# A change to a kernel

A Trainium2 kernel in raw Bass. Each change is traced through the code before it is run; then its result is given, and at the end why.

## The inputs

From the reference program:

~~~python
D_MODEL = 1024
BATCH = 1
SEQ = 256
DEPTH = 2
DEC_BATCH = 8
DEC_SEQ = 8
PAST_LEN = 2048
PAGE_SIZE = 128
BRANCH_WIDTH = D_MODEL // 2
N_BRANCH = 3
LRU_WIDTH = BRANCH_WIDTH
LRU_BLOCKS = 8
LRU_BLOCK = LRU_WIDTH // LRU_BLOCKS
CONV_WIDTH = 4
LRU_C = 8.0
MLA_HEADS = 8
QK_NOPE = 64
QK_ROPE = 32
QK_HEAD = QK_NOPE + QK_ROPE
V_HEAD = BRANCH_WIDTH // MLA_HEADS
Q_LORA = D_MODEL // 4
KV_LORA = D_MODEL // 4
ROPE_THETA = 10000.0
Q_BLOCK = 128
ATTN_SCALE = QK_HEAD ** -0.5
CHUNK = 128
SGU_WIDTH = BRANCH_WIDTH
SGU_GROUPS = 4
SGU_GROUP_DIM = SGU_WIDTH // SGU_GROUPS
D_FF = ((8 * D_MODEL + 3 * 256 - 1) // (3 * 256)) * 256
EPS = 1e-6
NEG_INF = -1e30
OFF_CQ = LRU_WIDTH
OFF_CKV = OFF_CQ + Q_LORA
OFF_KPE = OFF_CKV + KV_LORA
OFF_U = OFF_KPE + QK_ROPE
OFF_V = OFF_U + SGU_WIDTH
OFF_G = OFF_V + SGU_WIDTH
IN_WIDTH = OFF_G + N_BRANCH * D_MODEL
kernel_name = 'hybrid_rglru_mla_chunkmlp_decode_step'
~~~

The reference program's inputs, by name, type and shape:

~~~text
x_prompt: float32 [1, 256, 1024]
x_sample: float32 [8, 8, 1024]
cache_kv_latent: float32 [2, 160, 128, 256]
cache_k_rope: float32 [2, 160, 128, 32]
page_table: int32 [8, 16]
state_rglru_h: float32 [2, 8, 512]
state_rglru_conv: float32 [2, 8, 3, 512]
attn_norm: float32 [2, 1024]
w_in: float32 [2, 1024, 5152]
conv_w: float32 [2, 4, 512]
conv_b: float32 [2, 512]
lru_gate_a_w: float32 [2, 8, 64, 64]
lru_gate_a_b: float32 [2, 8, 64]
lru_gate_x_w: float32 [2, 8, 64, 64]
lru_gate_x_b: float32 [2, 8, 64]
lru_lambda: float32 [2, 512]
q_a_norm: float32 [2, 256]
w_uq: float32 [2, 256, 768]
kv_a_norm: float32 [2, 256]
w_ukv: float32 [2, 256, 1024]
q_nope_norm: float32 [2, 64]
q_rope_norm: float32 [2, 32]
k_nope_norm: float32 [2, 64]
k_rope_norm: float32 [2, 32]
sgu_ln_g: float32 [2, 512]
sgu_ln_b: float32 [2, 512]
sgu_w: float32 [2, 4, 128, 128]
sgu_b: float32 [2, 4, 128]
w_branch: float32 [2, 3, 512, 1024]
w_out: float32 [2, 1024, 1024]
ffn_norm: float32 [2, 1024]
w_gate: float32 [2, 1024, 2816]
w_up: float32 [2, 1024, 2816]
w_down: float32 [2, 2816, 1024]
~~~

## The kernel

This version passes the check below. Parts that the changes do not touch are left out, as marked.

~~~python
from contextlib import ExitStack
import numpy as np
import concourse.bass as bass
from concourse import mybir
DEPTH, D, SEQ, NB, NT = 2, 1024, 256, 8, 8
TS = NB * NT
T = SEQ + TS
KT = D // 128
H, DN, DR, DV = 8, 64, 32, 64
HT = H * NT
KVL = 256
PAGE, NPG, PAST, NPHYS = 128, 16, 2048, 160
NF = 2816 // 128
UNIT = 1024
SLOTS = 3
N_A, N_D, N_E, N_F, N_G = 19, 36, 8, 2 * NF, NF
UNITS = N_A + N_D + N_E + N_F + N_G
U_D, U_E, U_F, U_G = N_A, N_A + N_D, N_A + N_D + N_E, N_A + N_D + N_E + N_F
assert UNITS % SLOTS == 0
EPS = 1e-6
SCALE = float((DN + DR) ** -0.5)
GELU_C = float(np.sqrt(2.0 / np.pi))
ROW = KVL + 2
CHUNK = 2
NCH = NPG // CHUNK
TBUF = 4
MASKED = -1e30
RROWS, RRAW, PHALF = 4, 8, 8
ROUND = 18
MERGE = (0, 2, 1)
def _columns(parts):
    at, n = {}, 0
    for name, width in parts:
        at[name] = (n, n + width)
        n += width
    return at, n
VEC, NVEC = _columns((("attn_g", 8), ("ffn_g", 8), ("conv_w", 16), ("conv_b", 4), ("ba", 4), ("bx", 4),
                      ("lam", 4), ("qa_g", 2), ("kva_g", 2), ("qn_g", 1), ("kn_g", 1), ("qr_g", 1),
# ... lines 39 to 45 stand in the diff
    ctx = ExitStack()
    def sb(name, shape, dt=f32, on=None):
        return (on or ctx).enter_context(nc.sbuf_tensor(name, shape, dt))
    x = sb("x", [128, KT, T])
    h_hi, h_lo = sb("h_hi", [128, KT, T], f32r), sb("h_lo", [128, KT, T], f32r)
    raw = sb("raw", [128, SLOTS, UNIT])
    w_hi, w_lo = sb("w_hi", [128, SLOTS, UNIT], f32r), sb("w_lo", [128, SLOTS, UNIT], f32r)
    const = sb("const", [128, NCONST])
    ones = sb("ones", [128, 128])
    vec = sb("vec", [128, NVEC])
    rb = sb("rb", [128, T])
    small = sb("small", [128, 48])
    hlast = sb("hlast", [128, 4, 1 + NB])
    convn = sb("convn", [128, 4, 1 + NB, 3])
    table = sb("table", [1, NB * NPG], i32)
    y0_hi, y0_lo = sb("y0_hi", [128, 4, T], f32r), sb("y0_lo", [128, 4, T], f32r)
    under_y2 = ExitStack()
    v_tokens = sb("v_tokens", [128, 3, 4 * 128], on=under_y2)
    under_y2.close()
    y2_hi, y2_lo = sb("y2_hi", [128, 4, T], f32r), sb("y2_lo", [128, 4, T], f32r)
    st1 = ExitStack()
    va = sb("va", [128, 4, T], on=st1)
    ua = sb("ua", [128, 4, T], on=st1)
    xpp = sb("xpp", [128, 4, 3 + SEQ], on=st1)
    xps = sb("xps", [128, 4, NB, 3 + NT], on=st1)
    xc = sb("xc", [128, 4, T], on=st1)
# ... lines 72 to 75 left out
    y1_hi, y1_lo = sb("y1_hi", [128, 4, T], f32r), sb("y1_lo", [128, 4, T], f32r)
# ... lines 77 to 83 left out
    wv = sb("wv", [128, 2, H * DV], on=st)
    st2 = ExitStack()
    before_scores = ExitStack()
    ksq = sb("ksq", [128, 4, T], on=before_scores)
    before_scores.close()
    sp_ = sb("sp_", [128, 3, 384], on=st2)
    pst = sb("pst", [128, 3, 8], on=st2)
    beside_scores = sb("beside_scores", [128, 4 * T - 3 * 384 - 24], on=st2)
    kpe = sb("kpe", [128, T], on=st2)
    lat = sb("lat", [128, 2, T], on=st2)
    lat_hi, lat_lo = sb("lat_hi", [128, 2, T], f32r, on=st2), sb("lat_lo", [128, 2, T], f32r, on=st2)
    qn = sb("qn", [128, 4, T], on=st2)
    qpe = sb("qpe", [128, 2, T], on=st2)
    st3 = ExitStack()
    tmp8 = sb("tmp8", [128, KT, T], on=st3)
    cq = sb("cq", [128, 2, T], on=st3)
    cq_hi, cq_lo = sb("cq_hi", [128, 2, T], f32r, on=st3), sb("cq_lo", [128, 2, T], f32r, on=st3)
    rt = sb("rt", [128, 2, T], on=st3)
    wgate = sb("wgate", [128, 2, 4, 128], on=st3)
    ge = sb("ge", [128, 4, T], on=st3)
    wsp = sb("wsp", [128, 4, 128], on=st3)
    wss = sb("wss", [TS, 4, TS], on=st3)
    sbias = sb("sbias", [128, 4, T], on=st3)
    wk_raw = sb("wk_raw", [128, 2, 2, 256], on=st3)
    wkT = sb("wkT", [128, 4, 256], on=st3)
# ... lines 109 to 119 stand in the diff
    olatT = sb("olatT", [128, 2, H, TS], on=st4)
    olat = sb("olat", [128, KVL + 2], on=st4)
    m1 = sb("m1", [128, HT], on=st4)
    snp = sb("snp", [TS, HT], on=st4)
    mx = sb("mx", [HT, 1 + HT + 2], on=st4)
    linv = sb("linv", [128, 2], on=st4)
    beside_kpe = sb("beside_kpe", [128, 121], on=st4)
    under_merge = ExitStack()
    th = sb("th", [128, 12, T], on=under_merge)
    acc = sb("acc", [128, 4, T], on=under_merge)
    under_merge.close()
    tpage = sb("tpage", [128, TBUF, CHUNK, 384], on=st4)
    lt_hi = sb("lt_hi", [128, 2, CHUNK, 384], f32r, on=st4)
    ksqp = sb("ksqp", [128, 2, 512], on=st4)
    sraw = sb("sraw", [128, 2, NPG, HT], on=st4)
    kss = sb("kss", [128, 2, NPG, H], on=st4)
    mxh = sb("mxh", [128, NPG // 2, HT], on=st4)
    prob = sb("prob", [128, NPG, HT], on=st4)
    p_hl = sb("p_hl", [128, PHALF, 2 * HT], f32r, on=st4)
    rrow = sb("rrow", [128, RRAW, KVL], on=st4)
    beside_rows = sb("beside_rows", [128, 768], on=st4)
    lt_lo = sb("lt_lo", [128, 2, CHUNK, 256], f32r, on=st4)
    r_hi, r_lo = sb("r_hi", [128, RROWS, ROW], f32r, on=st4), sb("r_lo", [128, RROWS, KVL], f32r, on=st4)
    st4.close()
    st.close()
# ... lines 145 to 151 left out
    PS = ctx.enter_context(nc.psum_tensor("PS", [128, 8, 512], f32))
# ... lines 153 to 167 left out
        def at(self, l, n):
            return l * self.per_layer + (n + self.credit)
# ... lines 170 to 180 left out
    bank_free = [Signal(f"bank_free{b}", BANK_USES[b], credit=1) for b in range(8)]
# ... lines 182 to 215 left out
    gth = Signal("gelu_tanh", 2)
    gelu = Signal("gelu_ready", 2)
# ... lines 218 to 228 left out
    sgu_y = Signal("sgu_gated", 1)
    y2h = Signal("y2_hi_ready", 1)
    y2_ready = Signal("y2_ready", 1)
# ... lines 232 to 238 left out
    wk_ready = Signal("wk_split", 1)
# ... lines 240 to 256 left out
    ps_mm = Signal("prompt_scores", H)
    ps_max = Signal("prompt_max", H)
    ps_exp = Signal("prompt_exp", H)
    ps_prob = Signal("prompt_prob", H)
    ps_tr = Signal("prompt_prob_transposed", H)
    ps_pT = Signal("prompt_probT", H)
    ps_pv = Signal("prompt_pv", H)
    y1h = Signal("y1_hi_prompt", 4)
    y1p = Signal("y1_prompt", 4)
# ... lines 266 to 340 left out
    def _(sp):
        sp.dma_start(raw[:, 0, :], ins["stream"][0]).then_inc(raw_in[0].sem, 16)
        for i in range(2):
            sp.dma_start(x[:, 4 * i:4 * i + 4, :], ins["xT"][:, 4 * i:4 * i + 4, :]).then_inc(x_moved[i].sem, 16)
        for s in range(1, SLOTS):
            sp.dma_start(raw[:, s, :], ins["stream"][s]).then_inc(raw_in[s].sem, 16)
        sp.dma_start(const[:], ins["consts"]).then_inc(consts_in.sem, 16)
        sp.dma_start(table[:], ins["page_table"]).then_inc(consts_in.sem, 16)
        def stream(l, first, groups):
            with sp.Fori(0, groups) as g:
                for s in range(SLOTS):
                    sp.wait_ge(lo_done.sem, l * UNITS + (g * SLOTS + (first * SLOTS + s + 1)))
                    sp.dma_start(raw[:, s, :], ins["stream"][bass.ds(l * UNITS + (g * SLOTS + (first * SLOTS + s + SLOTS)), 1)].rearrange(
# ... lines 354 to 358 left out
        def load_tpages(l, b, c, of):
            at = of[CHUNK * c:CHUNK * c + CHUNK]
            if not (isinstance(b, int) and b == 0 and c < TBUF):
                sp.wait_ge(pt_lo.sem, pt_lo.at(l, b * NCH + (c + 1 - TBUF)))
                sp.wait_ge(pt_rope.sem, pt_rope.at(l, b * NCH + (c + 1 - TBUF)))
            for i in range(CHUNK):
                sp.dma_start(tpage[:, c % TBUF, i, :],
                             ins["tcache"][bass.ds(l * NPHYS + at[i], 1)].rearrange("o p n -> p (o n)")
                             ).then_inc(tpage_in[c % TBUF].sem, 16)
        def load_rows(l, q, m, of):
            at = of[2 * m:2 * m + 2]
            if not (isinstance(q, int) and q == 0 and m < 4):
                sp.wait_ge(rows_split.sem, rows_split.at(l, q * (NPG // 2) + (m - 3)))
            for i in range(2):
                sp.dma_start(rrow[:, (2 * m + i) % RRAW, :],
                             ins["rcache"][bass.ds(l * NPHYS + at[i], 1)].rearrange("o p n -> p (o n)")
                             ).then_inc(rows_in[m % 4].sem, 16)
        def sequence(l, b):
            of = pages_at(b)
            for c in range(NCH):
                load_tpages(l, b, c, of)
                if c == 0:
                    if not (isinstance(b, int) and b < 3):
                        load_rows(l, b - 3, 7, pages_at(b - 3))
                    if not (isinstance(b, int) and b < 2):
                        older = pages_at(b - 2)
                elif not (isinstance(b, int) and b < 2):
                    load_rows(l, b - 2, c - 1, older)
        def weights(l, u):
            sp.wait_ge(lo_done.sem, l * UNITS + (u - SLOTS + 1))
            sp.dma_start(raw[:, u % SLOTS, :], ins["stream"][bass.ds(l * UNITS + u, 1)].rearrange(
                "o p n -> p (o n)")).then_inc(raw_in[u % SLOTS].sem, 16)
        def layer(l, groups):
            stream(l, 0, 6)
# ... lines 393 to 402 stand in the diff
            weights(l, U_D + 3)
            weights(l, U_D + 4)
            with sp.Fori(0, (NB - 4) // 2) as i:
                sequence(l, 2 * i + 3)
                sequence(l, 2 * i + 4)
            sequence(l, NB - 1)
            q, u = NB - 2, U_D + 5
            load_rows(l, q - 1, 7, pages_at(q - 1))
            of, last = pages_at(q), pages_at(q + 1)
            for m in range(5):
                load_rows(l, q, m, of)
            weights(l, u)
            load_rows(l, q, 5, of)
            weights(l, u + 1)
            weights(l, u + 2)
            load_rows(l, q, 6, of)
            load_rows(l, q, 7, of)
            weights(l, u + 3)
            load_rows(l, q + 1, 0, last)
            load_rows(l, q + 1, 1, last)
            weights(l, u + 4)
            load_rows(l, q + 1, 2, last)
            load_rows(l, q + 1, 3, last)
            weights(l, u + 5)
            weights(l, u + 6)
# ... lines 428 to 434 left out
        sp.wait_ge(consts_in.sem, 32)
        with sp.Fori(0, DEPTH - 1) as l:
            layer(l, UNITS // SLOTS - 7)
        layer(DEPTH - 1, UNITS // SLOTS - 8)
        sp.wait_ge(x_ready.sem, (DEPTH * 2 + 1) * KT)
        sp.dma_start(outs["yT"], x[:]).then_inc(x_moved[0].sem, 16)
        sp.wait_ge(x_moved[0].sem, 32)
        sp.wait_ge(out_sent.sem, DEPTH * out_sent.per_layer)
    @block.gpsimd
    def _(pool):
        nc.gpsimd.memset(ones[:], 1.0).then_inc(consts_set.sem, 1)
        with pool.Fori(0, DEPTH) as l:
# ... lines 447 to 465 left out
            def gelu_argument(n, src):
                pool.wait_ge(gsq.sem, gsq.at(l, n + 1))
                pool.sem_inc(waits_passed, 1)
                nc.gpsimd.tensor_scalar(ge[:], ge[:], 0.044715, 1.0, ALU.mult, ALU.add)
                pool.drain()
                nc.gpsimd.tensor_tensor(ge[:], ge[:], src[:], ALU.mult).then_inc(garg.sem, 1)
            gelu_argument(0, va)
# ... lines 473 to 478 left out
            nc.gpsimd.tensor_tensor(comb_lo[:, :, :, 32:288], wk_raw[:], f(comb_hi[:, :, :, 32:288]), ALU.subtract).then_inc(wk_ready.sem, 1)
# ... lines 480 to 502 left out
            gelu_argument(1, ua)
            pool.wait_ge(vln.sem, vln.at(l, 1))
            pool.sem_inc(waits_passed, 1)
            pool.dma_start(outs["vrows"][bass.ds(l, 1)].rearrange("o p k t -> p (o k) t"), va[:, :, SEQ:T]).then_inc(out_sent.sem, 16)
            pool.wait_ge(sn_copied.sem, sn_copied.at(l, 1))
            pool.sem_inc(waits_passed, 1)
            pat = [[8, NB], [0, H], [1, NT]]
# ... lines 510 to 512 left out
            nc.gpsimd.affine_select(out=snew[:], in_=snew[:], compare_op=ALU.is_ge, fill=MASKED, base=0,
                                                pattern=[[-8, NB], [0, H], [0, NT]], channel_multiplier=1).then_inc(sn_ready.sem, 1)
# ... lines 515 to 567 left out
            pool.wait_ge(y1p.sem, y1p.at(l, 4))
# ... lines 569 to 585 left out
    def _(pe):
# ... lines 587 to 620 left out
        def project(l):
# ... lines 622 to 666 left out
            pe.wait_ge(gelu.sem, gelu.at(l, 1))
            grouped(PS[:, 1, 0:T], ones[:], [va[:, j, :] for j in range(4)]).then_inc(mean_mm.sem, 1)
# ... lines 669 to 677 left out
            grouped(PS[:, 6, 0:T], ones[:], [ge[:, j, :] for j in range(4)]).then_inc(var_mm.sem, 1)
            pe.wait_ge(wk_ready.sem, wk_ready.at(l, 1))
# ... lines 680 to 691 left out
            for k, b in ((0, 6), (1, 3)):
                pe.wait_ge(bank_free[b].sem, banks.take(l, b))
                for j in range(4):
                    last = mm(PS[:, b, 128 * j:128 * j + 128], wkT[:, j, 128 * k:128 * k + 128],
                              qz[:, 2 * j:2 * j + 2, SEQ:T], start=True, stop=True)
# ... lines 697 to 701 left out
        def spatial_and_attention_inputs(l):
            def v_transposed(c, b):
# ... lines 704 to 706 left out
                for g in range(4):
                    last = nc.tensor.transpose(PS[0:n, b, 128 * g:128 * g + 128], va[:, g, 128 * c:128 * c + n], cst("ident"))
# ... lines 709 to 716 left out
            for hh in range(4):
                last = mm(PS[:, 6, 128 * hh:128 * hh + 128], cst("sel")[:, 128 * hh:128 * hh + 128],
                          qpe[:, :, SEQ:T], start=True, stop=True)
# ... lines 720 to 722 left out
            for k in range(2):
                last = nc.tensor.transpose(PS[0:TS, 7, 128 * k:128 * k + 128], lat[:, k, SEQ:T], cst("ident"))
# ... lines 725 to 734 left out
                last.then_inc(vp_mm.sem, 1)
            pe.wait_ge(kT_ready.sem, kT_ready.at(l, 1))
            pe.wait_ge(bank_free[2].sem, banks.take(l, 2))
            pe.wait_ge(qpz_ready.sem, qpz_ready.at(l, 1))
            mm(PS[0:TS, 2, :], kpe[:, SEQ:T], qpz[:, :, SEQ:T], start=True, stop=False)
            for j in range(4):
                last = mm(PS[0:TS, 2, 128 * j:128 * j + 128], kT[:, j, SEQ:T], qz[:, 2 * j:2 * j + 2, SEQ:T],
                          start=False, stop=j == 3)
            last.then_inc(sn_mm.sem, 1)
        def spatial(l):
            pe.wait_ge(sgu_w.sem, sgu_w.at(l, 1))
            for g in range(4):
                pe.wait_ge(bank_free[4 + g].sem, banks.take(l, 4 + g))
                for c in range(2):
                    pe.wait_ge(vT.sem, vT.at(l, c + 1))
                    mm(PS[:, 4 + g, 128 * c:128 * c + 128], v_tokens[:, c, 128 * g:128 * g + 128], wsp[:, g, :], start=True, stop=True)
                pe.wait_ge(vT.sem, vT.at(l, 3))
                mm(PS[:, 4 + g, SEQ:T], v_tokens[0:TS, 2, 128 * g:128 * g + 128], wss[:, g, :], start=True, stop=True).then_inc(sgu_mm.sem, 1)
        def prompt_attention(l):
            def scores(h):
                b = h % 2
                pe.wait_ge(bank_free[b].sem, banks.take(l, b))
                for qt, c0, n in ((0, 0, 128), (1, 128, 256)):
                    t = slice(128 * qt, 128 * qt + 128)
                    mm(PS[:, b, c0:c0 + n], qz[:, h, t], kT[:, h // 2, 0:n], start=True, stop=False)
# ... lines 760 to 766 stand in the diff
                o = PS[64 * (h % 2):64 * (h % 2) + 64, ob, :]
                mm(o[:, 0:256], vp[:, 0, 64 * h:64 * h + 64], pT[:, h % 2, 0:256], start=True, stop=False)
                mm(o[:, 128:256], vp[:, 1, 64 * h:64 * h + 64], pT[:, h % 2, 256:384], start=False, stop=True).then_inc(ps_pv.sem, 1)
            scores(0)
            scores(1)
            spatial(l)
            pe.wait_ge(vp_ready.sem, vp_ready.at(l, 2))
            for h in range(H):
                if h + 2 < H:
                    scores(h + 2)
                b = 2 + h % 2
                pe.wait_ge(ps_prob.sem, ps_prob.at(l, h + 1))
                pe.wait_ge(bank_free[b].sem, banks.take(l, b))
                for i in range(3):
                    last = nc.tensor.transpose(PS[:, b, 128 * i:128 * i + 128], sp_[:, h % 3, 128 * i:128 * i + 128], cst("ident"))
                last.then_inc(ps_tr.sem, 1)
                if h:
                    values(h - 1)
            values(H - 1)
        def rotary_bank(p, par):
            return 4 + par if p < NPG // 2 else 6
        def keys(l, b, p, par):
            s, t, i = p % 2, p // CHUNK % 2, p % CHUNK
            if i == 0:
                pe.wait_ge(pt_lo.sem, pt_lo.at(l, b * NCH + (p // CHUNK + 1)))
# ... lines 792 to 890 left out
        def pages_end_and_first_round(l):
# ... lines 892 to 927 left out
            pe.wait_ge(y2_ready.sem, y2_ready.at(l, 1))
# ... lines 929 to 938 left out
        y_tiles = [(y0_hi, y0_lo), (y1_hi, y1_lo), (y2_hi, y2_lo)]
# ... lines 940 to 1003 left out
        assert banks.base == BANK_USES, banks.base
    @block.scalar
    def _(act):
        def A(out, in_, func, **kw):
            return nc.scalar.activation(out, in_, func, **kw)
        def release(b):
            act.drain().then_inc(bank_free[b].sem, 1)
        def split(l, c, i=0, step=0):
# ... lines 1012 to 1014 left out
            A(w_hi[:, s, :], raw[:, s, :], ACT.Copy).then_inc(hi_done.sem, 1)
# ... lines 1016 to 1019 left out
        def norm(l, n, tmp):
# ... lines 1021 to 1027 left out
            release(4)
            if n == 0:
                split(l, 1)
            for j in range(4):
                act.wait_ge(ht_ready.sem, ht_ready.at(l, 4 * n + j + 1))
                A(h_hi[:, 2 * j:2 * j + 2, :], tmp[:, 2 * j:2 * j + 2, :], ACT.Copy).then_inc(hh_ready.sem, 1)
# ... lines 1034 to 1036 left out
        def evac(l, u, bank, dst, sq):
            act.wait_ge(unit_done.sem, unit_done.at(l, u + 1))
            A(dst, PS[:, bank, 0:T], ACT.Copy)
# ... lines 1040 to 1042 left out
            release(bank)
# ... lines 1044 to 1047 left out
        def conv_rows(l, u, bank):
            j = u - 2
            act.wait_ge(unit_done.sem, unit_done.at(l, u + 1))
            A(xpp[:, j, 3:], PS[:, bank, 0:SEQ], ACT.Copy)
            A(xps[:, j, :, 3:], PS[:, bank, SEQ:T].rearrange("p (b t) -> p b t", b=NB), ACT.Copy)
            act.drain().then_inc(a_copied.sem, 1)
            release(bank)
        def project(l):
# ... lines 1056 to 1064 left out
            release(5)
# ... lines 1066 to 1070 left out
            A(cq_hi[:], cq[:], ACT.Copy).then_inc(chi.sem, 1)
# ... lines 1072 to 1080 left out
            evac(l, 9, 1, va[:, 0, :], None)
# ... lines 1082 to 1084 left out
            release(6)
            release(7)
# ... lines 1087 to 1089 left out
            evac(l, 10, 2, va[:, 1, :], None)
            act.wait_ge(cscaled.sem, cscaled.at(l, 2))
            A(lat_hi[:], lat[:], ACT.Copy).then_inc(chi.sem, 1)
            split(l, 13)
            evac(l, 11, 3, va[:, 2, :], None)
            split(l, 14)
            evac(l, 12, 0, va[:, 3, :], None)
            A(ge[:], va[:], ACT.Square).then_inc(gsq.sem, 1)
            act.wait_ge(params.sem, params.at(l, 1))
            for j in range(4):
                for g, dst, hb in ((0, tr, S_HBA), (1, ti, S_HBX)):
# ... lines 1101 to 1103 left out
                    release(b)
            split(l, 15)
            for m, bank in ((0, 1), (1, 2), (2, 3), (3, 0)):
# ... lines 1107 to 1110 left out
                A(qn[:, m, :], PS[:, bank, 0:T], ACT.Copy)
                A(tmp8[:, 4 + m, :], PS[:, bank, 0:T], ACT.Square)
                act.drain().then_inc(uq_copied.sem, 1)
                release(bank)
            split(l, 16)
            for m, bank in ((0, 1), (1, 2)):
# ... lines 1117 to 1120 left out
                A(qpe[:, m, :], PS[:, bank, 0:T], ACT.Copy)
                A(tmp8[:, m, :], PS[:, bank, 0:T], ACT.Square)
                act.drain().then_inc(uq_copied.sem, 1)
                release(bank)
            act.wait_ge(garg.sem, garg.at(l, 1))
            A(ge[:], ge[:], ACT.Tanh, scale=GELU_C).then_inc(gth.sem, 1)
# ... lines 1127 to 1132 left out
            evac(l, 15, 3, ua[:, 0, :], None)
            act.wait_ge(qstat.sem, qstat.at(l, 1))
            log_mean(tmp8[:, 4:8, :], PS[:, 4:8, 0:T], DN)
            for b in range(4, 8):
                release(b)
            act.wait_ge(lru_gated.sem, lru_gated.at(l, 1))
            act.wait_ge(lru_clamped.sem, lru_clamped.at(l, 1))
            act.wait_ge(gelu.sem, gelu.at(l, 1))
            A(ge[:], mu[:], ACT.Ln, bias=ones[:, 0:1])
# ... lines 1142 to 1144 left out
            evac(l, 16, 0, ua[:, 1, :], None)
# ... lines 1146 to 1149 left out
            A(ge[:], va[:], ACT.Square).then_inc(varsq.sem, 1)
            evac(l, 17, 2, ua[:, 2, :], None)
            act.wait_ge(qstat.sem, qstat.at(l, 2))
            log_mean(tmp8[:, 0:2, :], PS[:, 4:6, 0:T], DR)
            release(4)
            release(5)
            act.wait_ge(var_mm.sem, var_mm.at(l, 1))
            log_mean(rb[:], PS[:, 6, 0:T], 512, scale=0.25)
            release(6)
            root(tmp8[:, 0:2, :]).then_inc(qrs.sem, 1)
            root(rb[:]).then_inc(sgu_rs.sem, 1)
            evac(l, 18, 3, ua[:, 3, :], None)
        def spatial_and_attention_inputs(l):
            act.wait_ge(lru_h.sem, lru_h.at(l, 1))
            A(y0_hi[:], ti[:], ACT.Copy).then_inc(y0h.sem, 1)
            act.wait_ge(qn_ready.sem, qn_ready.at(l, 1))
            for j, b in enumerate((0, 1, 2, 7)):
                act.wait_ge(kT_mm.sem, kT_mm.at(l, j + 1))
                A(kT[:, j, :], PS[:, b, 0:T], ACT.Copy)
                A(ksq[:, j, :], PS[:, b, 0:T], ACT.Square)
                act.drain().then_inc(kT_copied.sem, 1)
                release(b)
            A(ge[:], ua[:], ACT.Square).then_inc(gsq.sem, 1)
            def v_copied(c, b):
                n = 128 if c < 2 else TS
                act.wait_ge(vT_mm.sem, vT_mm.at(l, c + 1))
                A(v_tokens[0:n, c, :], PS[0:n, b, :], ACT.Copy).then_inc(vT.sem, 1)
                release(b)
            act.wait_ge(sgu_scaled.sem, sgu_scaled.at(l, 1))
            for j in range(4):
                last = A(va[:, j, :], va[:, j, :], ACT.Identity, scale=sm(S_HLN, j), bias=v("ln_b", j))
# ... lines 1181 to 1183 left out
            for b in range(4):
                release(b)
            root(ksq[:]).then_inc(krs.sem, 1)
            v_copied(0, 4)
            v_copied(1, 5)
            v_copied(2, 3)
            act.wait_ge(y0_ready.sem, y0_ready.at(l, 1))
            act.wait_ge(sel_mm.sem, sel_mm.at(l, 1))
            for jt in range(2):
                last = A(q128[:, :, 32 * jt:32 * jt + 32].rearrange("p b (h t) -> p h b t", h=4),
                         PS[:, 6, :].rearrange("p (h j b t) -> p h j b t", h=4, j=2, b=NB)[:, :, jt], ACT.Copy)
            last.then_inc(q128_hi.sem, 1)
            act.wait_ge(latT_mm.sem, latT_mm.at(l, 1))
            A(latnew[:, 0:KVL], PS[0:TS, 7, 0:KVL], ACT.Copy)
            A(latnew[:, KVL:], ones[0:TS, 0:2], ACT.Copy)
            release(7)
            for c in range(2):
                act.wait_ge(vp_mm.sem, vp_mm.at(l, c + 1))
                A(vp[:, c, :], PS[:, c, :], ACT.Copy).then_inc(vp_ready.sem, 1)
                release(c)
            act.drain().then_inc(latnew_ready.sem, 1)
            act.wait_ge(garg.sem, garg.at(l, 2))
            A(ge[:], ge[:], ACT.Tanh, scale=GELU_C).then_inc(gth.sem, 1)
        def prompt_attention(l):
            def exps(h):
                s, cols = h % 3, pst[:, h % 3, :]
                act.wait_ge(ps_max.sem, ps_max.at(l, h + 1))
                A(sp_[:, s, 0:128], sp_[:, s, 0:128], ACT.Exp, scale=SCALE, bias=cols[:, 2:3], accum_out=cols[:, 4:5])
                A(sp_[:, s, 128:384], sp_[:, s, 128:384], ACT.Exp, scale=SCALE, bias=cols[:, 3:4], accum_out=cols[:, 5:6])
# ... lines 1213 to 1228 stand in the diff
                act.wait_ge(ps_tr.sem, ps_tr.at(l, h + 1))
                if h >= 2:
# ... lines 1231 to 1238 stand in the diff
            A(lt_hi[:, c % 2], tpage[:, c % TBUF], ACT.Copy).then_inc(pt_hi.sem, 1)
        def seq_log(l, b, par):
            act.wait_ge(pk_ss.sem, pk_ss.at(l, b * NPG + NPG))
            A(kss[:, par], kss[:, par], ACT.Ln, scale=1.0 / DN, bias=eps_t)
        def seq_rs(l, b, par):
            act.drain()
            A(kss[:, par], kss[:, par], ACT.Exp, scale=-0.5).then_inc(s_rs.sem, 1)
        def page_rows_hi(l, q, m):
            act.wait_ge(rows_in[m % 4].sem, rows_in[m % 4].at(l, rows_pair(q, m)))
            if not (isinstance(q, int) and q == 0 and m < 2):
                act.wait_ge(pv_mm.sem, pv_mm.at(l, q * NPG + (2 * m - 2)))
            at, src = slice(2 * (m % 2), 2 * (m % 2) + 2), slice(2 * (m % 4), 2 * (m % 4) + 2)
            A(r_hi[:, at, 0:KVL], rrow[:, src, :], ACT.Copy).then_inc(rows_hi.sem, 1)
        def seq_exp(l, b, par):
            act.wait_ge(s_sub.sem, s_sub.at(l, b + 1))
            if not (isinstance(b, int) and b == 0):
                act.wait_ge(p_split.sem, p_split.at(l, b * 4))
            A(prob[:], nope(par), ACT.Exp, scale=SCALE)
            A(snp[:], snp[:], ACT.Exp, scale=SCALE).then_inc(s_exp.sem, 1)
        def sequence(l, b, par, tail=True, last=False):
            q0 = 0 if par else 288
            if not (isinstance(b, int) and b < 2):
                act.wait_ge(s_exp.sem, s_exp.at(l, b - 1))
            for p in range(NPG):
                s = p % 2
# ... lines 1264 to 1272 left out
                A(sraw[:, par, p, :].rearrange("p (g c) -> p g c", g=2), PS[:, 2 * s:2 * s + 2, q0:q0 + 32], ACT.Copy).then_inc(pk_s.sem, 1)
# ... lines 1274 to 1293 left out
        def gate(l, r, j):
# ... lines 1295 to 1298 left out
            release(j % 4)
        def merged_hi(l, k):
            act.wait_ge(mg_sum.sem, mg_sum.at(l, k + 1))
            A(mg_hi[:, k, :], acc[:, k % 4, :], ACT.Copy).then_inc(mgh.sem, 1)
        def pages_end_and_first_round(l):
# ... lines 1304 to 1339 left out
            A(y1_hi[:, :, SEQ:T], PS[:, 6, 0:4 * TS].rearrange("p (j t) -> p j t", j=4), ACT.Copy).then_inc(yvh.sem, 1)
# ... lines 1341 to 1352 left out
        def ffn(l):
# ... lines 1354 to 1361 left out
            release(4)
            for j in range(4):
                act.wait_ge(ht_ready.sem, ht_ready.at(l, 4 + j + 1))
                A(h_hi[:, 2 * j:2 * j + 2, :], tmpf[:, 2 * j:2 * j + 2, :], ACT.Copy).then_inc(hh_ready.sem, 1)
            def hidden(fi, c, i, step, bank, s):
# ... lines 1367 to 1373 left out
                A(dst, fhd[:, s, :], ACT.Copy).then_inc(ff_h.sem, 1)
# ... lines 1375 to 1393 left out
    def _(dve):
        V = nc.vector
        def release(b):
            dve.drain().then_inc(bank_free[b].sem, 1)
# ... lines 1398 to 1401 left out
        def lo(out, whole, hi_):
            return V.tensor_tensor(out, whole, f(hi_), ALU.subtract)
        def over(t, n, at=1):
            return t.rearrange("p (o t) -> p o t", o=1).to_broadcast([t.shape[0], n, t.shape[1]])
        def lru_parameters(l):
# ... lines 1407 to 1412 left out
            V.tensor_tensor(sm(S_GQK), v("qn_g"), v("kn_g"), ALU.mult)
        def lru_softplus_start(l):
# ... lines 1415 to 1420 left out
            V.tensor_tensor(s, s, sm(S_E, 0, 4), ALU.mult)
            dve.drain()
            V.tensor_tensor(q, s, s, ALU.mult)
            V.memset(p, 1.0 / 17.0)
            dve.drain()
        def lru_softplus_terms(odds):
            q, p = sm(S_Q, 0, 4), sm(S_P, 0, 4)
            for odd in odds:
                V.tensor_tensor(p, p, q, ALU.mult)
# ... lines 1430 to 1432 left out
        def lru_softplus_end(l):
            s, q, p = sm(S_S, 0, 4), sm(S_Q, 0, 4), sm(S_P, 0, 4)
            V.tensor_tensor(p, p, s, ALU.mult)
            V.tensor_scalar(q, v("lam", 0, 4), -1.0, 0.0, ALU.mult, ALU.max)
            dve.drain()
            V.scalar_tensor_tensor(q, p, 2.0, q, ALU.mult, ALU.add)
# ... lines 1439 to 1441 left out
        def norm(l, n, tmp, gain):
# ... lines 1443 to 1447 left out
            def pair_lo(j):
                dve.wait_ge(hh_ready.sem, hh_ready.at(l, 4 * n + j + 1))
                lo(h_lo[:, 2 * j:2 * j + 2, :], tmp[:, 2 * j:2 * j + 2, :], h_hi[:, 2 * j:2 * j + 2, :]).then_inc(h_ready.sem, 1)
            for j in range(4):
                for m in (2 * j, 2 * j + 1):
                    last = V.scalar_tensor_tensor(tmp[:, m, :], x[:, m, :], v(gain, m), rb[:], ALU.mult, ALU.mult)
                last.then_inc(ht_ready.sem, 1)
                if j:
                    pair_lo(j - 1)
            pair_lo(3)
# ... lines 1458 to 1460 left out
        def project(l):
# ... lines 1462 to 1464 left out
            def conv(j):
                dve.wait_ge(a_copied.sem, a_copied.at(l, 2 + j + 1))
                outs_ = (xc[:, j, 0:SEQ], xc[:, j, SEQ:T].rearrange("p (b t) -> p b t", b=NB))
                srcs = (lambda k: xpp[:, j, k:k + SEQ], lambda k: xps[:, j, :, k:k + NT])
                for o, src in zip(outs_, srcs):
                    V.tensor_scalar(o, src(0), v("conv_w", j), v("conv_b", j), ALU.mult, ALU.add)
                for k in (1, 2, 3):
                    dve.drain()
                    for o, src in zip(outs_, srcs):
                        last = V.scalar_tensor_tensor(o, src(k), v("conv_w", 4 * k + j), o, ALU.mult, ALU.add)
# ... lines 1475 to 1486 left out
            for k in range(2):
                last = V.scalar_tensor_tensor(cq[:, k, :], cq[:, k, :], v("qa_g", k), rt[:, 0, :], ALU.mult, ALU.mult)
# ... lines 1489 to 1494 left out
            lo(cq_lo[:], cq[:], cq_hi[:]).then_inc(clo.sem, 1)
# ... lines 1496 to 1500 left out
            V.tensor_copy(convn[:, :, 0, :], xpp[:, :, SEQ:SEQ + 3])
# ... lines 1502 to 1505 left out
            for k in range(2):
                last = V.scalar_tensor_tensor(lat[:, k, :], lat[:, k, :], v("kva_g", k), rt[:, 1, :], ALU.mult, ALU.mult)
            last.then_inc(cscaled.sem, 1)
            V.scalar_tensor_tensor(kpe[:], kpe[:], v("kr_g"), rt[:, 0, :], ALU.mult, ALU.mult).then_inc(cscaled.sem, 1)
            split(l, 12)
            dve.wait_ge(chi.sem, chi.at(l, 2))
            lo(lat_lo[:], lat[:], lat_hi[:]).then_inc(clo.sem, 1)
# ... lines 1513 to 1515 left out
            V.scalar_tensor_tensor(ti[:], ti[:], 1.0, xc[:], ALU.add, ALU.mult).then_inc(lru_gated.sem, 1)
# ... lines 1517 to 1520 left out
            V.tensor_tensor(rt[:, 1, :], PS[:, 4, 0:T], cst("sin"), ALU.mult)
            release(4)
            V.tensor_tensor(kpe[:], kpe[:], cst("cos"), ALU.mult)
            dve.drain()
            V.tensor_tensor(kpe[:], kpe[:], rt[:, 1, :], ALU.add).then_inc(kpe_ready.sem, 1)
            dve.wait_ge(gth.sem, gth.at(l, 1))
            V.scalar_tensor_tensor(va[:], ge[:], 1.0, va[:], ALU.add, ALU.mult).then_inc(gelu.sem, 1)
# ... lines 1528 to 1531 left out
            V.tensor_tensor(mu[:], mu[:], ge[:], ALU.subtract).then_inc(lru_diff.sem, 1)
            split(l, 18)
            dve.wait_ge(mean_mm.sem, mean_mm.at(l, 1))
            V.scalar_tensor_tensor(va[:], over(PS[:, 1, 0:T], 4), -1.0 / 512, va[:], ALU.mult, ALU.add).then_inc(centred.sem, 1)
            release(1)
            dve.wait_ge(qrs.sem, qrs.at(l, 1))
            dve.wait_ge(q_zeroed.sem, q_zeroed.at(l, 1))
            for r in range(2):
                rows = slice(64 * r, 64 * r + 64)
                last = V.scalar_tensor_tensor(qz[rows].rearrange("p (j r) t -> p r j t", r=2)[:, r], qn[rows], sm(S_GQK)[rows],
                                              tmp8[rows, 4:8, :], ALU.mult, ALU.mult)
# ... lines 1543 to 1546 left out
            V.scalar_tensor_tensor(ti[:], ti[:], 0.5, mu[:], ALU.mult, ALU.mult)
            dve.drain()
            first_a = tr[:, :, SEQ:T].rearrange("p j (b t) -> p j b t", b=NB)[:, :, :, 0]
            first_b = ti[:, :, SEQ:T].rearrange("p j (b t) -> p j b t", b=NB)[:, :, :, 0]
            first_m = mu[:, :, SEQ:T].rearrange("p j (b t) -> p j b t", b=NB)[:, :, :, 0]
            V.tensor_tensor(first_m, first_a, v("h0", 0, 4 * NB).rearrange("p (j b) -> p j b", j=4), ALU.mult)
            dve.drain()
            V.tensor_tensor(first_b, first_b, first_m, ALU.add)
            V.memset(first_a, 0.0)
            dve.drain()
            for j in range(4):
                V.tensor_tensor_scan(ti[:, j, :], tr[:, j, :], ti[:, j, :], 0.0, ALU.mult, ALU.add)
            dve.drain()
            V.tensor_copy(hlast[:, :, 0], ti[:, :, SEQ - 1])
            V.tensor_copy(hlast[:, :, 1:], ti[:, :, SEQ:T].rearrange("p j (b t) -> p j b t", b=NB)[:, :, :, NT - 1])
            dve.drain().then_inc(lru_h.sem, 1)
            dve.wait_ge(qrs.sem, qrs.at(l, 2))
            V.scalar_tensor_tensor(qpe[:], qpe[:], v("qr_g"), tmp8[:, 0:2, :], ALU.mult, ALU.mult).then_inc(qn_ready.sem, 1)
        def spatial_and_attention_inputs(l):
            dve.wait_ge(sgu_rs.sem, sgu_rs.at(l, 1))
            V.tensor_tensor(va[:], va[:], over(rb[:], 4), ALU.mult).then_inc(sgu_scaled.sem, 1)
            dve.wait_ge(abs_mm.sem, abs_mm.at(l, 1))
            for k, b in ((0, 6), (1, 3)):
                last = V.tensor_copy(qabs[:, k].rearrange("p b (h t) -> p h b t", h=H),
                                     PS[:, b, :].rearrange("p (h b t) -> p h b t", h=H, b=NB))
            last.then_inc(abs_ready.sem, 1)
            for b in (6, 3):
                release(b)
            dve.wait_ge(y0h.sem, y0h.at(l, 1))
            lo(y0_lo[:], ti[:], y0_hi[:]).then_inc(y0_ready.sem, 1)
            dve.wait_ge(qrot_mm.sem, qrot_mm.at(l, 2))
            V.tensor_tensor(tmp8[:, 2:4, :], PS[:, 4:6, 0:T], over(cst("sin"), 2), ALU.mult)
            release(4)
            release(5)
            V.tensor_tensor(qpe[:], qpe[:], over(cst("cos"), 2), ALU.mult)
            dve.drain()
            V.tensor_tensor(qpe[:], qpe[:], tmp8[:, 2:4, :], ALU.add).then_inc(qpe_ready.sem, 1)
            dve.wait_ge(krs.sem, krs.at(l, 1))
            V.tensor_tensor(kT[:], kT[:], ksq[:], ALU.mult).then_inc(kT_ready.sem, 1)
            dve.wait_ge(q128_hi.sem, q128_hi.at(l, 1))
            for r in (1, 3):
                rows = slice(32 * r, 32 * r + 32)
                for jt in range(2):
                    dst = q128[rows, :, 32 * jt:32 * jt + 32].rearrange("p b (h t) -> p h b t", h=4)
                    src = PS[rows, 6, :].rearrange("p (h j b t) -> p h j b t", h=4, j=2, b=NB)[:, :, jt]
# ... lines 1592 to 1606 stand in the diff
                s, cols = h % 3, pst[:, h % 3, :]
                dve.wait_ge(ps_mm.sem, ps_mm.at(l, h + 1))
                V.tensor_tensor(sp_[:, s, :], PS[:, h % 2, 0:384], cst("mask"), ALU.add)
                release(h % 2)
                V.tensor_reduce(cols[:, 0:1], sp_[:, s, 0:128], AX.X, ALU.max)
                V.tensor_reduce(cols[:, 1:2], sp_[:, s, 128:384], AX.X, ALU.max)
                dve.drain()
                V.tensor_scalar_mul(cols[:, 2:4], cols[:, 0:2], -SCALE).then_inc(ps_max.sem, 1)
            masked_max(0)
            masked_max(1)
            dve.wait_ge(sn_mm.sem, sn_mm.at(l, 1))
# ... lines 1618 to 1646 stand in the diff
        def finished_scores(l, b, par, second):
            dve.wait_ge(s_rs.sem, s_rs.at(l, b + 1))
            dve.wait_ge(pk_s.sem, pk_s.at(l, b * NPG + NPG))
            half = NPG // 2
            at, bank = (slice(half, NPG), 6) if second else (slice(0, half), 4 + par)
            inv = kss[:, par, at].rearrange("p a (h o) -> p a h o", o=1).to_broadcast([128, half, H, NT])
            by_head = sraw[:, par, at].rearrange("p a (h t) -> p a h t", h=H)
            V.tensor_tensor(by_head, by_head, inv, ALU.mult)
            dve.drain()
            into = sraw[:, par, at].rearrange("p a c -> p (a c)")
            last = V.tensor_tensor(into, into, PS[:, bank, :], ALU.add)
            last.then_inc(s_rot.sem, 1)
        def of_seq(t, b):
            return t[:, b, :] if isinstance(b, int) else t[:, bass.ds(b, 1), :].rearrange("p o c -> p (o c)")
        def halves_max(l, b, par):
            dve.drain()
            V.tensor_tensor(mxh[:], sraw[:, par, 0:NPG // 2], sraw[:, par, NPG // 2:NPG], ALU.max)
        def page_max(l, b, par):
            dve.drain()
            V.tensor_reduce(m1[:], mxh[:].rearrange("p a c -> p c a"), AX.X, ALU.max)
            dve.drain()
            V.tensor_tensor(m1[0:TS, :], m1[0:TS, :], of_seq(snew, b), ALU.max).then_inc(s_m1.sem, 1)
        def row_max(l, b, par):
            dve.wait_ge(s_m1T.sem, s_m1T.at(l, b + 1))
            V.tensor_reduce(mx[:, 0:1], PS[0:HT, 4 + par, 0:128], AX.X, ALU.max)
# ... lines 1672 to 1688 left out
        def keep(l, b, bank):
            dve.wait_ge(s_oT.sem, s_oT.at(l, b + 1))
            for k in range(2):
                last = V.tensor_copy(olatT[:, k, :, bass.ds(b * NT, NT)],
                                     PS[:, bank, 192 + 64 * k:256 + 64 * k].rearrange("p (h t) -> p h t", h=H))
            last.then_inc(s_done.sem, 1)
        def sequence(l, b, par, tail=True, older=True, last=False):
            for p in range(NPG):
                s = p % 2
                if p % CHUNK == 0:
                    if p + CHUNK < NPG:
                        pages_lo(l, b, p // CHUNK + 1)
                    elif not last:
                        pages_lo(l, b + 1, 0)
                dve.wait_ge(pk_sq.sem, pk_sq.at(l, b * NPG + (p + 1)))
                V.tensor_reduce(kss[:, par, p, :], ksqp[:, s, :].rearrange("p (h c) -> p h c", h=H), AX.X, ALU.add).then_inc(pk_ss.sem, 1)
# ... lines 1705 to 1730 left out
        def branch(l, r, o):
# ... lines 1732 to 1738 left out
            if n == 0:
                V.scalar_tensor_tensor(acc[:, a, :], th[:, j, :], 1.0, PS[:, a, 0:T], ALU.add, ALU.mult)
                release(a)
            else:
                V.scalar_tensor_tensor(th[:, j, :], th[:, j, :], 1.0, PS[:, a, 0:T], ALU.add, ALU.mult)
                release(a)
                last = V.tensor_tensor(acc[:, a, :], acc[:, a, :], th[:, j, :], ALU.add)
                if n == MERGE[2]:
                    last.then_inc(mg_sum.sem, 1)
        def merged_lo(l, k):
            dve.wait_ge(mgh.sem, mgh.at(l, k + 1))
            lo(mg_lo[:, k, :], acc[:, k % 4, :], mg_hi[:, k, :]).then_inc(mg.sem, 1)
        def pages_end_and_first_round(l):
# ... lines 1752 to 1784 left out
            lo(y1_lo[:, :, SEQ:T], PS[:, 6, 0:4 * TS].rearrange("p (j t) -> p j t", j=4), y1_hi[:, :, SEQ:T]).then_inc(y1_ready.sem, 1)
# ... lines 1786 to 1803 left out
        def ffn(l):
            for m in range(KT):
                split(l, U_E + m + 2)
                dve.wait_ge(unit_done.sem, unit_done.at(l, U_E + m + 1))
                V.scalar_tensor_tensor(x[:, m, :], PS[:, m % 4, 0:T], 0.5, x[:, m, :], ALU.mult, ALU.add).then_inc(x_ready.sem, 1)
                release(m % 4)
            norm(l, 1, tmpf, "ffn_g")
            def hidden(fi, c, i, step, gb, ub, s):
# ... lines 1812 to 1814 left out
                V.scalar_tensor_tensor(fth[:, s, :], fth[:, s, :], 1.0, PS[:, gb, 0:T], ALU.add, ALU.mult)
                release(gb)
                split(l, c + 3, i, step)
                dve.wait_ge(unit_done.sem, unit_done.at(l, u + 2))
                V.tensor_tensor(fhd[:, s, :], fth[:, s, :], PS[:, ub, 0:T], ALU.mult).then_inc(ff_p.sem, 1)
                release(ub)
                dve.wait_ge(ff_h.sem, ff_h.at(l, fi + 1))
                if isinstance(fi, int):
                    lo(hid_lo[:, fi, :], fhd[:, s, :], hid_hi[:, fi, :]).then_inc(hid.sem, 1)
                else:
                    lo(hid_lo[:, bass.ds(fi, 1), :].rearrange("p o t -> p (o t)"), fhd[:, s, :],
# ... lines 1826 to 1835 left out
            for m in range(KT):
# ... lines 1837 to 1840 left out
                V.scalar_tensor_tensor(x[:, m, :], PS[:, m, 0:T], 0.5, x[:, m, :], ALU.mult, ALU.add).then_inc(x_ready.sem, 1)
                release(m)
# ... lines 1843 to 1862 left out
def _layer_stream(p, l):
# ... lines 1864 to 1866 left out
    uq = p["w_uq"][l].reshape(256, H, DN + DR)
# ... lines 1868 to 1895 left out
def _constants():
# ... lines 1897 to 1904 left out
    pos = np.concatenate([np.arange(SEQ), np.tile(PAST + np.arange(NT), NB)]).astype(np.float32)
# ... lines 1906 to 1923 left out
def _layout(p):
    L = range(DEPTH)
    ukv = p["w_ukv"].reshape(DEPTH, 2, 128, H, DN + DV)
# ... lines 1927 to 1949 left out
def kernel(**inputs):
# ... lines 1951 to 1966 left out
    return (y[:SEQ].reshape(1, SEQ, D), y[SEQ:].reshape(NB, NT, D),
            lat[:, :SEQ].reshape(DEPTH, 1, SEQ, KVL), kpe[:, :SEQ].reshape(DEPTH, 1, SEQ, DR),
            hl[:, :1], cn[:, :1],
            lat[:, SEQ:].reshape(DEPTH, NB, NT, KVL), kpe[:, SEQ:].reshape(DEPTH, NB, NT, DR),
            hl[:, 1:], cn[:, 1:], vr.reshape(DEPTH, NB, NT, 512))
~~~

## The check

Each version is built for the chip and then run in the instruction-level simulator with its race detector on. The run must end, and the outputs must be finite and agree with the reference within bounds. A version can fail by a data race, a semaphore race, a deadlock, NaN or inf, wrong values, a read of memory that it has not written, or a refusal by the build. The simulator fills memory that was never written with NaN and refuses most reads of bytes that still belong to an earlier tile.

## Change 1, to the kernel above

~~~diff
--- before.py
+++ after.py
@@ -39,7 +39,7 @@
                       ("kr_g", 1), ("ln_g", 4), ("ln_b", 4), ("h0", 4 * NB), ("conv0", 4 * NB * 3)))
 CONST, NCONST = _columns((("ident", 128), ("blk64", 128), ("blk32", 128), ("rot", 128), ("sel", 512),
                           ("cos", T), ("sin", T), ("mask", 384), ("fold", 128)))
-BANK_USES = [36, 36, 35, 35, 13, 18, 16, 8]
+BANK_USES = [36, 36, 35, 35, 12, 17, 17, 9]
 def build_program(nc, ins, outs):
     f32, f32r, i32 = mybir.dt.float32, mybir.dt.float32r, mybir.dt.int32
     ALU, ACT, AX = mybir.AluOpType, mybir.ActivationFunctionType, mybir.AxisListType
@@ -109,11 +109,11 @@
     qpz = sb("qpz", [128, H, T], on=st3)
     st3.close()
     st3 = ExitStack()
-    under_keys = sb("under_keys", [128, 4, T], on=st3)
+    pT = sb("pT", [128, 2, 384], on=st3)
+    under_keys = sb("under_keys", [128, 512], on=st3)
     kT = sb("kT", [128, 4, T], on=st3)
     qz = sb("qz", [128, H, T], on=st3)
     vp = sb("vp", [128, 2, H * DV], on=st3)
-    pT = sb("pT", [128, 2, 384], on=st3)
     st3.close()
     st2.close()
     st4 = ExitStack()
@@ -393,10 +393,10 @@
             weights(l, U_D + 2)
             sp.wait_ge(latnew_ready.sem, latnew_ready.at(l, 1))
             sp.wait_ge(qn_ready.sem, qn_ready.at(l, 1))
-            sp.wait_ge(sgu_y.sem, sgu_y.at(l, 1))
             of = pages_at(0)
             for c in range(NCH):
                 load_tpages(l, 0, c, of)
+            sp.wait_ge(sgu_y.sem, sgu_y.at(l, 1))
             sequence(l, 1)
             sp.wait_ge(p_free.sem, p_free.at(l, 1))
             sequence(l, 2)
@@ -760,7 +760,7 @@
                     last = mm(PS[:, b, c0:c0 + n], qpz[:, h, t], kpe[:, 0:n], start=False, stop=True)
                 last.then_inc(ps_mm.sem, 1)
             def values(h):
-                ob = 4 + (h // 2) % 2
+                ob = 4 + h // 2
                 if h % 2 == 0:
                     pe.wait_ge(bank_free[ob].sem, banks.take(l, ob))
                 pe.wait_ge(ps_pT.sem, ps_pT.at(l, h + 1))
@@ -1213,16 +1213,14 @@
                 act.drain().then_inc(ps_exp.sem, 1)
             def pair_hi(j):
                 act.wait_ge(ps_pv.sem, ps_pv.at(l, 2 * j + 2))
-                A(y1_hi[:, j, 0:SEQ], PS[:, 4 + j % 2, 0:SEQ], ACT.Copy).then_inc(y1h.sem, 1)
+                A(y1_hi[:, j, 0:SEQ], PS[:, 4 + j, 0:SEQ], ACT.Copy).then_inc(y1h.sem, 1)
             exps(0)
             for h in range(H):
                 if h + 1 < H:
                     exps(h + 1)
-                if h == 0:
+                if h == 4:
                     act.wait_ge(sgu_y.sem, sgu_y.at(l, 1))
                     A(y2_hi[:], va[:], ACT.Copy).then_inc(y2h.sem, 1)
-                if h == 2:
-                    act.wait_ge(y2_ready.sem, y2_ready.at(l, 1))
                 if h == 1:
                     act.wait_ge(qpz_ready.sem, qpz_ready.at(l, 1))
                     pages_hi(l, 0, 0)
@@ -1231,8 +1229,11 @@
                     act.wait_ge(ps_pv.sem, ps_pv.at(l, h - 1))
                 A(pT[:, h % 2, :], PS[:, 2 + h % 2, 0:384], ACT.Copy).then_inc(ps_pT.sem, 1)
                 release(2 + h % 2)
-                if h and h % 2 == 0:
-                    pair_hi(h // 2 - 1)
+                if h == 6:
+                    act.wait_ge(y2_ready.sem, y2_ready.at(l, 1))
+                    pair_hi(0)
+                    pair_hi(1)
+            pair_hi(2)
             pair_hi(3)
         def pages_hi(l, b, c):
             act.wait_ge(tpage_in[c % TBUF].sem, tpage_in[c % TBUF].at(l, tpages_all(b, c)))
@@ -1592,15 +1593,18 @@
                     last = V.tensor_tensor(dst, src, f(dst), ALU.subtract)
             last.then_inc(q128_ready.sem, 1)
             release(6)
-        def spatial(l):
-            dve.wait_ge(gth.sem, gth.at(l, 2))
-            V.scalar_tensor_tensor(ua[:], ge[:], 1.0, ua[:], ALU.add, ALU.mult).then_inc(gelu.sem, 1)
+        def spatial_sums(l):
             dve.wait_ge(sgu_mm.sem, sgu_mm.at(l, 4))
             dve.wait_ge(small_in.sem, small_in.at(l, 64))
             dve.wait_ge(out_sent.sem, out_sent.at(l, 80))
             V.tensor_tensor(va[:], PS[:, 4:8, 0:T], sbias[:], ALU.add)
             for b in range(4, 8):
                 release(b)
+        def spatial_gelu(l):
+            dve.wait_ge(gth.sem, gth.at(l, 2))
+            V.scalar_tensor_tensor(ua[:], ge[:], 1.0, ua[:], ALU.add, ALU.mult).then_inc(gelu.sem, 1)
+        def spatial_gated(l):
+            dve.drain()
             V.scalar_tensor_tensor(va[:], ua[:], 0.5, va[:], ALU.mult, ALU.mult).then_inc(sgu_y.sem, 1)
         def prompt_attention(l):
             def masked_max(h):
@@ -1618,29 +1622,40 @@
             V.tensor_copy(snew[:].rearrange("p b (h t) -> p h b t", h=H),
                                        PS[0:TS, 2, :].rearrange("p (h b t) -> p h b t", h=H, b=NB)).then_inc(sn_copied.sem, 1)
             release(2)
-            spatial(l)
-            for h in range(H):
+            def normalised(h):
                 s, cols = h % 3, pst[:, h % 3, :]
                 dve.wait_ge(ps_exp.sem, ps_exp.at(l, h + 1))
                 V.reciprocal(cols[:, 6:8], cols[:, 4:6])
                 dve.drain()
                 V.tensor_scalar_mul(sp_[:, s, 0:128], sp_[:, s, 0:128], cols[:, 6:7])
                 V.tensor_scalar_mul(sp_[:, s, 128:384], sp_[:, s, 128:384], cols[:, 7:8]).then_inc(ps_prob.sem, 1)
-                if h + 2 < H:
-                    masked_max(h + 2)
-                if h == 0:
-                    dve.wait_ge(y2h.sem, y2h.at(l, 1))
-                    lo(y2_lo[:], va[:], y2_hi[:]).then_inc(y2_ready.sem, 1)
-                if h == 2:
-                    dve.wait_ge(wk_ready.sem, wk_ready.at(l, 1))
-                    pages_lo(l, 0, 0)
-                if h % 2 and h > 1:
-                    pair_lo(l, h // 2 - 1)
-            pair_lo(l, 3)
+            normalised(0)
+            spatial_sums(l)
+            masked_max(2)
+            normalised(1)
+            masked_max(3)
+            normalised(2)
+            masked_max(4)
+            spatial_gelu(l)
+            normalised(3)
+            masked_max(5)
+            spatial_gated(l)
+            normalised(4)
+            masked_max(6)
+            dve.wait_ge(wk_ready.sem, wk_ready.at(l, 1))
+            pages_lo(l, 0, 0)
+            normalised(5)
+            masked_max(7)
+            dve.wait_ge(y2h.sem, y2h.at(l, 1))
+            lo(y2_lo[:], va[:], y2_hi[:]).then_inc(y2_ready.sem, 1)
+            normalised(6)
+            normalised(7)
+            for j in range(4):
+                pair_lo(l, j)
         def pair_lo(l, j):
             dve.wait_ge(y1h.sem, y1h.at(l, j + 1))
-            lo(y1_lo[:, j, 0:SEQ], PS[:, 4 + j % 2, 0:SEQ], y1_hi[:, j, 0:SEQ]).then_inc(y1p.sem, 1)
-            release(4 + j % 2)
+            lo(y1_lo[:, j, 0:SEQ], PS[:, 4 + j, 0:SEQ], y1_hi[:, j, 0:SEQ]).then_inc(y1p.sem, 1)
+            release(4 + j)
         def pages_lo(l, b, c):
             dve.wait_ge(pt_hi.sem, pt_hi.at(l, b * NCH + (c + 1)))
             lo(lt_lo[:, c % 2], tpage[:, c % TBUF, :, 0:256], lt_hi[:, c % 2, :, 0:256]).then_inc(pt_lo.sem, 1)
~~~

### Trace

1. Hunks in order.
 - `BANK_USES`: banks 4 to 7 go from 13, 18, 16, 8 to 12, 17, 17, 9.
 - SBUF: `pT` moves from behind `vp` to the front of the second `st3`; `under_keys` shrinks to 512 columns.
 - SP: the `sgu_y` wait moves from before to after the `load_tpages` calls of sequence 0.
 - PE: `ob = 4 + h // 2`, so the value products use banks 4 to 7 once each.
 - ACT: `pair_hi` reads bank 4+j; `y2_hi` moves to h == 4; the `y2_ready` wait and pairs 0 and 1 move to h == 6; pairs 2 and 3 go after the loop.
 - DVE: `spatial` splits in three; the head loop is unrolled; `pages_lo`, `y2_lo` and `pair_lo` move.

2. Bank counts. Before, heads 0..7 gave pairs 0..3 in banks 4, 5, 4, 5; now 4, 5, 6, 7. Bank 4 loses one, 5 loses one, 6 and 7 gain one: 13-1=12, 18-1=17, 16+1=17, 8+1=9. `assert banks.base == BANK_USES` is consistent, and `pair_lo` releases `4 + j` once per take.

3. Bank ordering. `spatial` on PE takes 4..7 and `spatial_sums` reads them, then `for b in range(4, 8): release(b)`. values(0) waits `bank_free[4]`, values(4) bank 6, values(6) bank 7. ACT reads bank 4+j after `ps_pv` 2j+2, which is after both heads of that pair; DVE reads it after `y1h`. The two heads of a pair use partitions 0-63 and 64-127, so `start=True` of one clears bits only in its own quadrants, as the Trainium skill's PSUM page states. No two engines meet in a bank here.

4. Layout, in fp32 columns from the start of `st2` (T = 320). `sp_`, `pst` and filler 0-1280, `kpe` 1280-1600, `lat` 1600-2240, `lat_hi`/`lat_lo` 2240-3520, `qn` 3520-4800, `qpe` 4800-5440. First `st3`: `tmp8` 5440-8000, `cq` and its halves to 9920, `rt` to 10560, `wgate` to 11584, `ge` 11584-12864, `wsp` to 13376, `wss` to 13632, `sbias` to 14912, `wk_raw` to 15936.
 Second `st3`: `pT` 5440-6208, `under_keys` 6208-6720, `kT` from 6720 as before (768+512 = 1280). The old `pT` was 11584-12352, on top of `ge`.
 `st4`: `olatT` to `beside_kpe` fill 0-1600, `tpage` 1600-4672, `lt_hi` 4672-6208, `ksqp` 6208-7232, `rrow` 12096-14144, `lt_lo` 14912-15936.

5. Does `pT` meet `lt_hi`? `lt_hi[:, 0]` is 4672-5440 and `lt_hi[:, 1]` is 5440-6208, exactly `pT`. The copy at h == 1 is `pages_hi(l, 0, 0)`, slot 0, clear of `pT`. Slot 1 is for chunk 1, not issued inside the printed ACT head loop; before leaving, ACT's `pair_hi(3)` waits `ps_pv` 8, so PE has read `pT` to the end. Against `tmp8[:, 0:4]`: the last readers are DVE's `qpe` operations, ahead of `ps_prob`, then PE's transpose, then `ps_tr` before ACT writes `pT`. Closed.

6. `ge` now lives until `spatial_gelu`, after masked_max(4). New `pT` is off it, and `rrow` covers its tail; row loads start only in `sequence(2)`, after SP's `sgu_y`, which follows the `ge` and `sbias` reads on DVE. Closed.

7. Could the new order deadlock? DVE: normalised(0), sums (`sgu_mm` 4), max 2, norm 1, max 3, norm 2, max 4, gelu, norm 3 and so on. norm 3 needs `ps_exp` 4, from exps(3) at ACT's h = 2, which follows `pages_hi(0,0)` at h = 1 and so `tpage_in`. With the old SP position this would wait for `sgu_y`, which comes after norm 3; the hoist removes that cycle. ACT at h = 4: exps(5) needs `ps_max` 6 from masked_max(5), before `spatial_gated`; `sgu_y` follows without ACT's later work. DVE's `y2h` wait comes after masked_max(7), whose `ps_mm` 8 needs PE's h = 5, fed by `ps_prob` 5 and `ps_pT` 4: available. ACT's `y2_ready` at h = 6 needs only that; norm 7 needs exps(7), before that wait. SP's chunk 4 waits `pt_lo` and `pt_rope`, with `sgu_y` behind them, a producer that does not need SP again. No cycle appears.

8. `va` and `ua`: `spatial_sums` writes `va`, later drains and `dve.drain()` in `spatial_gated` order the product. `y1_hi` is written only after `y2_ready`, so after both readers of `va`. `pages_lo` keeps `wk_ready` for the `wk_raw` overlap. These close.

9. What else went with the moved SP wait? In the old order `sgu_y` came before any `tpage` load, and `sgu_y` comes after `dve.wait_ge(out_sent.sem, out_sent.at(l, 80))`. 80 is five DMAs of 16, one of them the printed `vrows`; the returned arrays are x, `lat`, `kpe`, `hl`, `cn`, `vr`, so the other four fit `lat`, `kpe`, `hlast`, `convn`. The first load writes `tpage[:, 0]`, columns 1600-2368, which covers `lat` 1600-2240.

10. Is `lat`'s outgoing DMA ordered against that load by the two waits that remain? `latnew_ready` is incremented by ACT after `kT_mm`, `latT_mm` and `vp_mm`: this covers PE's readers of `lat`, `lat_hi`, `lat_lo`. `qn_ready` comes from DVE after `qz` and covers `qn`. On the printed lines neither producer waits for `out_sent`; the only waits on it are DVE's in `spatial_sums` and SP's at the end. The Trainium skill's DMA page says only the full completion increment shows that a DMA is done, and that DMAs sharing engines are not ordered by queue. The Pool lines that issue the `lat` output are left out, so an extra wait there cannot be excluded.

11. Does the schedule help? `load_tpages(l, 0, 0)` has no wait of its own for c < 4. The output is likely to have finished long before, but that is timing, which an order checker does not take. `kpe` is outside `tpage`, so only `lat` is exposed.

12. Weighing. Banks, `pT`, `ge`, the y buffers and the progress of the four engines all close. The open item is the `tpage` write into `lat`: its ordering behind the output DMA was carried by `sgu_y`, and the printed lines supply no other carrier. A data race is the forecast, with doubt because the issuing lines are omitted; otherwise a pass would be expected.

Verdict before the run: it fails with a data race (chance of passing: 45 in 100).

### Result

The version failed with a data race.

~~~text
RaceCondition: Single-core race (core 0)
WRITE(lt_hi) without proper synchronization with prior op READ(pT) which is PE instruction #580, but this WRITE is only synchronized with PE instructions through #572.
Prior Instruction I-6177 :  PE Matmult wait:S[prompt_probT]>=R[PE_tmp_6154] out=[dt.float32@PS_set+2048:[[4096, 64], [1, 256]]] in=[dt.float32@pT_set:[[768, 128], [1, 256]], dt.float32@vp_set:[[1024, 128], [1, 64]]] start_tensor_calc=True stop_tensor_calc=False tile_size=(128, 64) tile_position=(0, 0) 
Current Instruction I-11115 : ACT Activation wait:S[tpages_loaded0]>=R[Activation_tmp_11112] out=[dt.float32r@lt_hi_set:[[1536, 128], [1, 768]]] in=[dt.float32@tpage_set:[[3072, 128], [1, 768]], 0, 1, 0] func=ActivationFunctionType.Copy  update:S[pages_hi]++1
~~~

## Trying a fix

The write is `pages_hi(l, 0, 0)` at h == 1, into `lt_hi[:, 0]`. The read is the first product of `values(0)`: `PS_set+2048` is bank 4, from `pT[:, 0]`. ACT has waited only for `ps_tr` 1; PE #573-576 are likely `scores(3)`, #577-579 head 1's transposes. Summed widths put `lt_hi[:, 0]` at 4672-5440 and `pT` at 5440, so trace step 5 saw no overlap. Likely the allocator rounds sizes up: at 32 bytes, `olat` (258), `mx` (67), `linv` (2) and `beside_kpe` (121) add 6+5+6+7 = 24 columns, so `lt_hi[:, 0]` ends at 5464. Moving `pT` to the front of `st3` set this off. A repair can leave slack; placing `under_keys` first costs no space and no new wait.

~~~diff
--- before.py
+++ after.py
@@ -110,6 +110,6 @@
     st3.close()
     st3 = ExitStack()
+    under_keys = sb("under_keys", [128, 512], on=st3)
     pT = sb("pT", [128, 2, 384], on=st3)
-    under_keys = sb("under_keys", [128, 512], on=st3)
     kT = sb("kT", [128, 4, T], on=st3)
     qz = sb("qz", [128, H, T], on=st3)
~~~

`pT` now spans 5952-6720, about 500 columns clear of `lt_hi[:, 0]`, and `kT` stays at 6720. It meets `lt_hi[:, 1]` and `ksqp`, both likely first written after ACT's `pair_hi(3)` has waited for `ps_pv` 8. It still lies in `tmp8[:, 0:4]`, whose DVE readers precede `ps_prob`. The first `tpage` load came before the reported copy, which speaks against the `lat` race. A later hidden fault remains possible, though a pass is more likely. Chance of passing: 80 in 100.

The patched version passed the check.

The run bears out the cause and the patch cures it: slot 0 and `pT` no longer share bytes. The patched version was not run on a chip. The 32-byte step fits the result but was not tested on its own. "ACT has waited only for `ps_tr` 1" is false: `exps(2)` had also waited for `ps_max` 3. The naming of PE #573-579 follows the printed order but assumes one instruction for each `mm`, whose lines are left out. That `lt_hi[:, 1]` and `ksqp` are first written after `ps_pv` 8 is a guess at left-out lines. Nothing of the change is given up.

## Why change 1 failed

The deciding rule, from the message: a write to shared bytes must be synchronised with the earlier read. Before the change the filler `under_keys` lay beneath the end of slot 0, so `values(0)` had no read there to order.

A chip with these addresses is exposed too: engines synchronise only through semaphores, as the Trainium skill's architecture page says, so head 0 can read page data as probabilities.

The trace in hindsight. The forecast was right, but by a wrong cause: steps 9 to 11 blamed `tpage` against `lat`'s output DMA. The patched version keeps the moved `sgu_y` wait, so the check does not object there; that doubt rested on left-out Pool lines, and the "other four" DMAs were a guess.

With the likely rounding to 32 bytes, step 4 is false in "`lt_hi` 4672-6208": it is 4696-6232. Its other `st4` ranges are unpadded too: `olatT` to `beside_kpe` fill 0-1624, and `tpage`, `ksqp`, `rrow` and `lt_lo` each lie 24 columns further on. Step 5 decided the matter wrongly with "slot 0, clear of `pT`": its "4672-5440" for slot 0 should read 4696-5464, and its "5440-6208, exactly `pT`" for slot 1 should read 5464-6232. Step 9's "columns 1600-2368" becomes 1624-2392, which covers `lat` only from 1624 on. Step 12's claim that `pT` closes falls with step 5.

The bank counts in step 2 hold.

To carry over. When a change moves a buffer among overlaid ones, add up both stacks with the allocator's padding of odd-sized tensors. Wherever the ranges then share bytes, check that each write is ordered after the earlier reads there. Where the padding is not known, do not rely on two ranges that only just fail to meet.
